# A change to a kernel

A Trainium2 kernel in raw Bass. Each change is traced through the code before it is run; then its result is given, and at the end why.

## The inputs

From the reference program:

~~~python
D_MODEL = 1024
BATCH = 1
SEQ = 1024
DEPTH = 1
DEC_BATCH = 8
DEC_SEQ = 8
PAST_LEN = 1024
PAGE_SIZE = 128
DIL_GROUPS = ((128, 1), (512, 4), (2048, 16))
N_GROUPS = 3
N_SLOTS = 8
HEAD_DIM = 64
ATT_W = N_GROUPS * N_SLOTS * HEAD_DIM
ATT_OUT = N_SLOTS * HEAD_DIM
ROPE_THETA = 10000.0
BAND_BLOCK = 128
D_CONV = D_MODEL
CONV_WIDTH = 3
PEER_HEADS = 8
PEER_N_KEYS = 128
PEER_N_EXPERTS = PEER_N_KEYS * PEER_N_KEYS
PEER_D_KEY = 256
PEER_TOPK = 16
PEER_CHUNK = 128
LN_EPS = 1e-5
DEEPNORM_ALPHA = (2.0 * DEPTH) ** 0.25
DEEPNORM_BETA = (8.0 * DEPTH) ** -0.25
N_IN = 3 * ATT_W + 3 * D_CONV + 2 * D_MODEL
NEG_INF = -1e30
kernel_name = "dilated_conv_peer_hybrid_step"
~~~

The reference program's inputs, by name, type and shape:

~~~text
x_prompt: float32 [1, 1024, 1024]
x_sample: float32 [8, 8, 1024]
cache_kv_w128: float32 [1, 8, 128, 2, 8, 64]
cache_kv_w512: float32 [1, 8, 512, 2, 8, 64]
cache_kv_w2048: float32 [1, 8, 1024, 2, 8, 64]
state_conv: float32 [1, 8, 2, 1024]
w_in: float32 [1, 1024, 9728]
conv_w: float32 [1, 3, 1024]
w_branch_attn: float32 [1, 512, 1024]
w_branch_conv: float32 [1, 1024, 1024]
w_out: float32 [1, 1024, 1024]
ln1_g: float32 [1, 1024]
ln1_b: float32 [1, 1024]
peer_w_q: float32 [1, 1024, 2048]
peer_keys_1: float32 [1, 128, 128]
peer_keys_2: float32 [1, 128, 128]
peer_u: float32 [1, 16384, 1024]
peer_v: float32 [1, 16384, 1024]
ln2_g: float32 [1, 1024]
ln2_b: float32 [1, 1024]
~~~

## The kernel

This version passes the check below. Parts that the changes do not touch are left out, as marked.

~~~python
import math
from contextlib import ExitStack
from dataclasses import dataclass
import numpy as np
import concourse.bass as bass
from concourse import mybir
from concourse.alu_op_type import AluOpType as ALU
ACT = mybir.ActivationFunctionType
F32 = mybir.dt.float32
F32R = mybir.dt.float32r
BF16 = mybir.dt.bfloat16
U32 = mybir.dt.uint32
AX = mybir.AxisListType
P = 128
D = 1024
KD = D // P
SEQ = 1024
DB, DS = 8, 8
NS = DB * DS
T = SEQ + NS
NT = (T + P - 1) // P
PT = SEQ // P
SLOTS, HD, NG = 8, 64, 3
AW = SLOTS * HD
ATT_W = NG * AW
SP = SLOTS // 2
# ... lines 27 to 31 left out
HEADS, KEYS, TOPK = 8, 128, 16
NEG = -1e30
LOW = -3.0e38
C_CONV = 3 * ATT_W
GTILES = 4
TA = GTILES * P
TB = T - TA
# ... lines 39 to 43 left out
NSTEP = NROW + HB * TAIL
# ... lines 45 to 55 left out
LATE = Half("B", GTILES, NT - GTILES, TA, TB, ((0, TB // 2), (TB // 2, TB // 2)), SEQ - TA)
def x_at(k, part, kk, t):
    half = EARLY if t < GTILES else LATE
# ... lines 59 to 62 left out
def split3(pe, out, lh, ll, rh, rl, first, last):
    pe.matmul(out, lh, rh, start=first, stop=False)
    pe.matmul(out, lh, rl, start=False, stop=False)
    return pe.matmul(out, ll, rh, start=False, stop=last)
def prompt_attn(nc, io, k):
    W3 = NG * P
    NC = 4
# ... lines 70 to 73 left out
    NU = len(units)
# ... lines 75 to 83 left out
        kind, where, _ = units[u]
# ... lines 85 to 88 left out
        kind, where, _ = units[u]
# ... lines 90 to 93 left out
    with ExitStack() as c:
        def sb(n, s, d=F32):
            return c.enter_context(nc.sbuf_tensor(n, s, d))
        def sem(n):
            return nc.alloc_semaphore(n)
        raw = sb("w_raw", [P, 2, 4, W3])
# ... lines 100 to 111 left out
        S = sb("S", [P, SR, 512])
# ... lines 113 to 115 left out
        ps = c.enter_context(nc.psum_tensor("a_ps", [P, 8, 512], F32))
        raw_in = [sem(f"raw_in{b}") for b in range(2)]
# ... lines 118 to 144 left out
        w_view = io["w_in"][0][:, :3 * ATT_W].rearrange("(f k p) (r g s c) -> r s f k p g c", f=2, k=4, r=3, g=NG, s=SP)
# ... lines 146 to 154 left out
        def _(sp):
            def load_half(s, ri, f):
                for kk in range(4):
                    sp.dma_start(raw[:, f, kk].rearrange("p (g c) -> p g c", g=NG),
                                 w_view[ORDER[ri], s, f, kk]).then_inc(raw_in[f], 16)
# ... lines 160 to 183 left out
            for s in range(SP):
# ... lines 185 to 206 left out
                sp.wait_ge(p_ready, s * NU + NN)
# ... lines 208 to 210 left out
                sp.wait_ge(p_ready, s * NU + NU)
# ... lines 212 to 222 left out
        def _(act):
            def split_half(s, ri, f):
                act.wait_ge(raw_in[f], (s * 3 + ri + 1) * 64)
                act.activation(parts(ri)[:, 0, 4 * f:4 * f + 4], raw[:, f], ACT.Copy).then_inc(w_hi_done, 1)
            def split_w(s, ri):
                for f in range(2):
                    split_half(s, ri, f)
            def split_x(t):
                act.wait_ge(x_in[t], 16)
                act.activation(x_at(k, "h", slice(None), t), x_raw(t), ACT.Copy).then_inc(x_hi, 1)
            def split_piece(s, x):
                if x % 4 == 0:
                    act.wait_ge(raw_in[x // 4], (s * 3 + 1) * 64)
# ... lines 236 to 238 left out
            def copy_turn(s, ri, t):
# ... lines 240 to 243 left out
                if s >= 1 and t == 0 and ri == 1:
                    act.wait_ge(o_kept, s * NU)
# ... lines 246 to 249 left out
            def exp(s, u):
# ... lines 251 to 253 left out
                act.wait_ge(s_free, s * NU + u + 1)
                act.activation(S[:, u % SR, :n], S[:, u % SR, :n], ACT.Exp, bias=st[:, 0:1], scale=-1.0,
                               accum_out=st[:, 1:2]).then_inc(p_ready, 1)
            def copy_probs(s, u):
                n = len(key_blocks(u)) * P
                act.wait_ge(pt_ready, s * NU + u + 1)
                if u >= 2:
                    act.wait_ge(o_ready, s * NU + u - 1)
# ... lines 262 to 299 left out
        def _(dve):
            def split_half(s, ri, f):
                dve.wait_ge(w_hi_done, (s * 3 + ri) * 2 + f + 1)
                hi, lo = (parts(ri)[:, w, 4 * f:4 * f + 4] for w in range(2))
                dve.tensor_tensor(lo, raw[:, f], hi.bitcast(F32), ALU.subtract).then_inc(w_lo_done, 1)
            def split_w(s, ri):
                for f in range(2):
                    split_half(s, ri, f)
# ... lines 308 to 336 left out
            def mask_scores(s, u):
# ... lines 338 to 340 left out
                dve.wait_ge(s_ready, s * NU + u + 1)
                if u >= SR:
                    dve.wait_ge(pt_ready, s * NU + u - SR + 1)
                dve.tensor_tensor_reduce(S[:, u % SR, :n], ps[:, s_bank(s, u), :n], mask[:, at:at + n], -SCALE, -LOW,
                                         ALU.add, ALU.min, st[:, 0:1]).then_inc(s_free, 1)
            def keep_out(s, u):
                kind, where, h = units[u]
                dst = O[:, 0, where] if kind == "N" else O[:, 1, r_tile(where)]
                dve.wait_ge(o_ready, s * NU + u + 1)
# ... lines 350 to 375 left out
            for s in range(SP):
# ... lines 377 to 379 left out
                for t in range(NT):
# ... lines 381 to 386 left out
                    if t == NT - 3:
                        split_w(s, 1)
                dve.wait_ge(consts, 64)
                for ri in (1, 2):
                    for t in range(NT if ri == 1 else PT):
# ... lines 392 to 396 left out
                        if t == 2 and ri == 1:
                            split_w(s, 2)
                mask_scores(s, 1)
                mask_scores(s, 2)
                for u in range(1, NU):
                    if u + 2 < NU:
# ... lines 403 to 408 left out
                keep_out(s, NU - 1)
            combine(SP - 1)
        @block.tensor
        def _(pe):
            def project(s, ri, t, rows=range(KD)):
# ... lines 414 to 416 left out
                for kk in rows:
                    m = split3(pe, ps[:n, z_bank(s, ri, t), :W3], x_at(k, "h", kk, t), x_at(k, "l", kk, t),
                               parts(ri)[:, 0, kk], parts(ri)[:, 1, kk], kk == 0, kk == KD - 1)
                if rows[-1] == KD - 1:
# ... lines 421 to 432 left out
            def scores(s, u):
                kind, where, _ = units[u]
                for x in (u, u + 1):
                    if x >= SR:
                        pe.wait_ge(s_free, s * NU + x - SR + 1)
# ... lines 438 to 443 left out
                for x, (g, j) in enumerate(blocks):
                    for h in range(2):
                        rows = slice(h * HD, (h + 1) * HD)
                        m = pe.matmul(ps[:, s_bank(s, u + h), x * P:(x + 1) * P], qT[rows, g, q * P:(q + 1) * P],
                                      kT[rows, g, j * P:(j + 1) * P], start=True, stop=True)
                        if x == len(blocks) - 1:
                            m.then_inc(s_ready, 1)
            def turn_probs(s, u):
                pe.wait_ge(p_ready, s * NU + u + 1)
                if u >= 2:
                    pe.wait_ge(pt_done, s * NU + u - 1)
# ... lines 455 to 457 left out
            def weigh_values(s, u):
                h = units[u][2]
                blocks = key_blocks(u)
                pe.wait_ge(pt_done, s * NU + u + 1)
                if u >= 2:
                    pe.wait_ge(o_kept, s * NU + u - 1)
# ... lines 464 to 480 left out
            for s in range(SP):
                if s >= 1:
                    pe.wait_ge(s_free, s * NU)
# ... lines 484 to 504 left out
                for u in range(2, NU):
# ... lines 506 to 508 left out
                    if u % 2 == 0 and u + 2 < NU:
                        scores(s, u + 2)
                    weigh_values(s, u - 1)
                weigh_values(s, NU - 1)
# ... lines 513 to 549 left out
def row_step(dve, k, y):
    s, x = divmod(y, HB)
# ... lines 552 to 559 left out
def row_gelus(act, k, y0, y1):
    for y in range(y0, y1):
        s, x = divmod(y, HB)
# ... lines 563 to 574 left out
def spread(y0, total, weights):
    return [y0 + total * sum(weights[:i]) // sum(weights) for i in range(len(weights) + 1)]
PREV_KEPT = (120, 504, 1016)
PIECES = [[(2, 4, 0)], [(2, 4, 1)], [(2, 4, 2)], [(2, 4, 3), (0, 1, 0)], [(1, 1, 0)]]
def load_branch(sp, k, io, j):
    wa, wc = (io[n][0].rearrange("(k p) (j c) -> j p k c", p=P, c=P) for n in ("w_branch_attn", "w_branch_conv"))
    sp.dma_start(k["r_raw"][:, :SP], wa[j]).then_inc(k["r_raw_in"], 16)
    sp.dma_start(k["r_raw"][:, SP:], wc[j]).then_inc(k["r_raw_in"], 16)
# ... lines 583 to 595 stand in the diff
        def sem(n):
            return nc.alloc_semaphore(n + half.name)
        raw = sb("c_raw", [P, RR, KD, P])
        wh, wl = sb("c_wh", [P, RW, KD, P], F32R), sb("c_wl", [P, RW, KD, P], F32R)
        rows_in_sb, cs = sb("cs_rows", [CS, D]), sb("cs", [P, KD, CS])
        ci, z = sb("ci", [P, N]), sb("z", [P, N])
        up, us = sb("u_prompt", [P, 2 + PR]), sb("u_sample", [P, DB, 2 + DS])
# ... lines 603 to 605 left out
        ps = c.enter_context(nc.psum_tensor("c_ps" + half.name, [P, 8, 512], F32))
        raw_in = [sem(f"c_raw_in{b}") for b in range(RR)]
        w_hi, w_lo = sem("c_w_hi"), sem("c_w_lo")
        z_ready = sem("c_z_ready")
        z_act, z_dve = sem("z_act"), sem("z_dve")
        gate_out = [sem(f"gate_out{x}") for x in range(2)]
        rows_in, cs_ready, cs_done = sem("rows_in"), sem("cs_ready"), sem("cs_done")
        last_ready, last_done, last_out = sem("last_ready"), sem("last_done"), sem("last_out")
# ... lines 614 to 624 stand in the diff
            return [y.rearrange("b r w s2 e -> b (r w s2 e)").rearrange("b (x n) -> b x n", x=parts)[b:b + 1, x]
                    .rearrange("o (e n) -> (o e) n", e=16) for y in (io[f"o_kv{g}_sample"][0, :, :n], old)]
        @block.sync
        def _(sp):
            def load(n):
                if n >= NQ:
                    return
# ... lines 632 to 640 stand in the diff
                sp.dma_start(io["s_gate"][x][j][:, half.lo:half.lo + N], gate[:, x]).then_inc(gate_out[x], 16)
            load(0)
            sp.dma_start(rows_in_sb[:NST], io["state_conv"][0].rearrange("b t d -> (b t) d")).then_inc(rows_in, 16)
            sp.dma_start(rows_in_sb[NST:], io["conv_w"][0]).then_inc(rows_in, 16)
            load(1)
            load(2)
            if half is LATE:
# ... lines 648 to 651 left out
            for n in range(NQ):
                store_gate(n)
                load(n + 5)
                if n == NQ // 2:
                    load_branch(sp, k, io, 0)
                if half is EARLY:
                    for piece in PIECES[n % NU]:
                        sp.dma_start(*cache_piece(*piece, n // NU)).then_inc(k["cache_moved"], 16)
            if half is LATE:
                sp.wait_ge(last_done, 2)
                sp.dma_start(io["o_conv_prompt"][0, 0], urows[:2]).then_inc(last_out, 16)
# ... lines 663 to 669 stand in the diff
                for r in range(y0 + rows + RING):
                    fetch_rows(pool, k, io, r)
        @block.scalar
        def _(act):
            act.wait_ge(cs_ready, 1)
            act.activation(cs[:], ps[:, 7, :KD * CS].rearrange("p (j s) -> p j s", j=KD), ACT.Copy).then_inc(cs_done, 1)
            def split(n):
                act.wait_ge(raw_in[n % RR], 16 * (n // RR + 1))
                if n >= RW:
                    act.wait_ge(z_ready, NC * (n - RW + 1))
                act.activation(wh[:, n % RW], raw[:, n % RR], ACT.Copy).then_inc(w_hi, 1)
            for n in range(RW - 1):
                split(n)
# ... lines 683 to 696 stand in the diff
                row_gelus(act, k, at_row[n], at_row[n + 1])
            if half is LATE:
                act.wait_ge(last_ready, 1)
# ... lines 700 to 702 left out
        def _(dve):
            def split(n):
                dve.wait_ge(w_hi, n + 1)
                dve.tensor_tensor(wl[:, n % RW], raw[:, n % RR], wh[:, n % RW].bitcast(F32), ALU.subtract).then_inc(w_lo, 1)
            def weigh_inputs(n, j):
                if half is EARLY:
# ... lines 709 to 713 left out
                evacuated(dve, n - 1, NC - 1)
                for x, (a, w) in enumerate(half.chunks):
# ... lines 716 to 719 left out
                    if w0 < w:
                        o = dve.tensor_tensor(us[:, :, 2:], src[:, w0:w].rearrange("p (b t) -> p b t", b=DB),
                                              ci[:, PR:].rearrange("p (b t) -> p b t", b=DB), ALU.mult)
                    o.then_inc(z_dve, 1)
                dve.drain()
            def taps(j):
                tap = [cs[:, j, NST + x:NST + x + 1] for x in range(3)]
                dve.tensor_scalar(z[:, :PR], up[:, 0:PR], tap[0], None, ALU.mult)
                if NSM:
                    zs = z[:, PR:].rearrange("p (b t) -> p b t", b=DB)
# ... lines 730 to 737 left out
                if half is EARLY:
# ... lines 739 to 743 left out
            def keep_conv(n, j):
                for x, (a, w) in enumerate(half.chunks):
                    dve.wait_ge(z_ready, NC * n + x + 1)
                    dve.tensor_tensor(z[:, a:a + w], ps[:, (n % RP) * NC + x, :w], z[:, a:a + w],
                                      ALU.mult).then_inc(z_dve, 1)
# ... lines 749 to 753 left out
            for n in range(RW - 1):
                split(n)
            dve.wait_ge(cs_done, 1)
# ... lines 757 to 763 stand in the diff
                if m == 2:
                    keep_conv(n, j)
                for y in range(at_row[n], at_row[n + 1]):
                    row_step(dve, k, y)
        @block.tensor
        def _(pe):
# ... lines 770 to 773 left out
            for n in range(NQ):
                pe.wait_ge(w_lo, n + 1)
                for x, (a, w) in enumerate(half.chunks):
                    if n >= RP:
                        evacuated(pe, n - RP, x)
                    for kk in range(KD):
                        o = split3(pe, ps[:, (n % RP) * NC + x, :w], wh[:, n % RW, kk], wl[:, n % RW, kk],
# ... lines 781 to 783 left out
            if half is LATE:
# ... lines 785 to 789 left out
def branches(nc, io, k, half, y0, rows):
    KW = SP + KD
    NC, N = len(half.chunks), half.n
    at_row = spread(y0, rows, [1] * KD)
    with ExitStack() as c:
        def sb(n, s, d=F32):
            return c.enter_context(nc.sbuf_tensor(n + half.name, s, d))
        def sem(n):
            return nc.alloc_semaphore(n + half.name)
        raw, raw_in = k["r_raw"], k["r_raw_in"]
        if half is EARLY:
            sb("r_out_gap", [P, k["rows_words"] - 2 * KD * TA - KW * P])
        sb("r_out_place", [P, KD, D])
        wh, wl = sb("r_wh", [P, 2, KW, P], F32R), sb("r_wl", [P, 2, KW, P], F32R)
# ... lines 804 to 806 left out
        ps = c.enter_context(nc.psum_tensor("r_ps" + half.name, [P, 8, 512], F32))
        att_in, att_hi, att_lo = sem("r_att_in"), sem("r_att_hi"), sem("r_att_lo")
        w_hi, w_lo = sem("r_w_hi"), sem("r_w_lo")
        br_ready, br_done = sem("br_ready"), sem("br_done")
        gate_in = [sem(f"r_gate_in{x}") for x in range(2)]
        block = c.enter_context(nc.Block(no_gpsimd_drain=half is LATE))
        cols = slice(half.lo, half.lo + N)
# ... lines 814 to 816 left out
        def _(sp):
            def load_w(j):
                if j >= KD:
                    return
                sp.wait_ge(w_lo, j)
                load_branch(sp, k, io, j)
            def load_gate(j):
# ... lines 824 to 827 left out
                sp.dma_start(gate[:, j % 2], io["s_gate"].rearrange("a j p n -> j p a n")[j][:, :, cols]).then_inc(gate_in[j % 2], 16)
            for s in range(SP):
                sp.dma_start(gate[:, s // 2, s % 2], io["s_att"][s][:, cols]).then_inc(att_in, 16)
            load_w(1)
# ... lines 832 to 834 left out
            for j in range(KD):
                load_w(j + 2)
# ... lines 837 to 839 left out
        def _(pool):
            if half is LATE:
                for r in range(y0 + RING, y0 + rows + RING):
                    fetch_rows(pool, k, io, r)
        @block.scalar
        def _(act):
            def split(j):
                act.wait_ge(raw_in, 32 * (j + 1))
                if j >= 2:
                    act.wait_ge(br_ready, NC * (j - 1))
                act.activation(wh[:, j % 2], raw[:], ACT.Copy).then_inc(w_hi, 1)
# ... lines 851 to 854 left out
            for j in range(KD):
                if j + 1 < KD:
                    split(j + 1)
                row_gelus(act, k, at_row[j], at_row[j + 1])
        @block.vector
        def _(dve):
            def split(j):
                dve.wait_ge(w_hi, j + 1)
                dve.tensor_tensor(wl[:, j % 2], raw[:], wh[:, j % 2].bitcast(F32), ALU.subtract).then_inc(w_lo, 1)
# ... lines 864 to 878 left out
            for j in range(KD):
# ... lines 880 to 882 left out
                for y in range(at_row[j], at_row[j + 1]):
                    row_step(dve, k, y)
        @block.tensor
        def _(pe):
            for j in range(KD):
                x = j % 2
                pe.wait_ge(w_lo, j + 1)
                for y, (a, w) in enumerate(half.chunks):
                    if j >= 2:
                        pe.wait_ge(br_done, NC * (j - 2) + y + 1)
                    for kk in range(KD):
                        split3(pe, ps[:, banks(j, 1) + y, :w], wh[:, x, SP + kk], wl[:, x, SP + kk],
                               k["cvh"][:, kk, a:a + w], k["cvl"][:, kk, a:a + w], kk == 0, kk == KD - 1)
                pe.wait_ge(att_lo, SP)
                for y, (a, w) in enumerate(half.chunks):
                    for kk in range(SP):
                        o = split3(pe, ps[:, banks(j, 0) + y, :w], wh[:, x, kk], wl[:, x, kk], atth[:, kk, a:a + w],
# ... lines 900 to 905 left out
        def sem(n):
            return nc.alloc_semaphore(f"{name}_{n}")
# ... lines 908 to 941 left out
def mix_ln1(nc, io, k, half, y0, rows):
    TL = half.tiles
    at_row = spread(y0, rows, [1] * TL)
    with ExitStack() as c:
        def sb(n, s, d=F32):
            return c.enter_context(nc.sbuf_tensor(n + half.name, s, d))
        def sem(n):
            return nc.alloc_semaphore(n + half.name)
        if half is EARLY:
# ... lines 951 to 956 left out
            wl = sb("o_wl", [P, KD, D], F32R)
            wh = sb("o_wh", [P, KD, D], F32R)
        else:
            wh = sb("o_wh", [P, KD, D], F32R)
            sb("w_out_gap", [P, 2 * KD * TB + (SP + KD) * P - KD * D])
            wl = sb("o_wl", [P, KD, D], F32R)
# ... lines 963 to 967 left out
        ps = c.enter_context(nc.psum_tensor("m_ps" + half.name, [P, 2, 2, D], F32))
        wraw_in = k["o_in"]
        w_hi, w_lo = sem("o_w_hi"), sem("o_w_lo")
# ... lines 971 to 975 left out
        block = c.enter_context(nc.Block(no_gpsimd_drain=half is LATE))
# ... lines 977 to 994 left out
        def _(act):
# ... lines 996 to 1003 left out
            for kk in range(KD):
                act.wait_ge(wraw_in[kk], 16 * (1 if half is EARLY else 2))
                act.activation(wh[:, kk], wraw[:, kk], ACT.Copy).then_inc(w_hi, 1)
# ... lines 1007 to 1012 left out
            for i in range(TL):
# ... lines 1014 to 1018 left out
                row_gelus(act, k, at_row[i], at_row[i + 1])
            turned(TL - 1)
        @block.vector
        def _(dve):
            N.start(dve)
            def split(i):
                x, n = i % 2, n_of(i)
                dve.wait_ge(m_hi, i + 1)
                for part in range(2):
                    rng = slice(part * KD // 2, (part + 1) * KD // 2)
# ... lines 1029 to 1031 left out
            for kk in range(KD):
                dve.wait_ge(w_hi, kk + 1)
                dve.tensor_tensor(wl[:, kk], wraw[:, kk], wh[:, kk].bitcast(F32), ALU.subtract).then_inc(w_lo, 1)
            def turned(i):
                n = n_of(i)
                cols = slice(i * P, i * P + n)
# ... lines 1038 to 1040 left out
            for i in range(TL):
# ... lines 1042 to 1055 left out
                for y in range(at_row[i], at_row[i + 1]):
# ... lines 1057 to 1059 left out
        def _(pool):
            for i in range(TL):
# ... lines 1062 to 1065 left out
                for r in range(at_row[i] + RING, at_row[i + 1] + RING):
# ... lines 1067 to 1070 left out
        def _(pe):
# ... lines 1072 to 1079 left out
            for i in range(TL):
# ... lines 1081 to 1084 left out
                for a in range(2):
                    for kk in range(KD):
                        if i == a == 0:
                            pe.wait_ge(w_lo, kk + 1)
                        m = split3(pe, ps[:n, 0, x, a * 512:(a + 1) * 512], mh[:, x, kk, :n], ml[:, x, kk, :n],
                                   wh[:, kk, a * 512:(a + 1) * 512], wl[:, kk, a * 512:(a + 1) * 512],
# ... lines 1091 to 1095 left out
def retrieve_early(nc, io, k):
    half = EARLY
    K = TOPK
    TL, N = half.tiles, half.n
    A, B = 4, 4
    NCAND = A * K + (K - A) * B
    CT = 9
    NEW = NG * DS
    W = CT * P + NEW
    COL = [0] + [P + NEW + P * j for j in range(CT - 1)]
    G = 32
    QB_AT, SC_AT = 6, 7
    S0 = 512 - P - NEW
    O0 = 2 * SP * NEW
    with ExitStack() as c:
        def sb(n, s, d=F32):
            return c.enter_context(nc.sbuf_tensor(n, s, d))
        def sem(n):
            return nc.alloc_semaphore(n)
        KT, V = sb("KT", [P, SP, W]), sb("cache_v", [P, CT, AW])
        S = sb("Ss", [P, W])
# ... lines 1117 to 1121 left out
        raw = sb("q_rawA", [P, 2, KD, P])
        wh, wl = sb("q_whA", [P, 2, KD, P], F32R), sb("q_wlA", [P, 2, KD, P], F32R)
# ... lines 1124 to 1144 left out
        ps = c.enter_context(nc.psum_tensor("q_psA", [P, 8, 512], F32))
# ... lines 1146 to 1148 left out
        raw_in = [sem(f"qA_raw_in{x}") for x in range(2)]
        w_hi, w_lo = sem("qA_w_hi"), sem("qA_w_lo")
        q_ready, q_hi, q_lo = sem("qA_ready"), sem("qA_hi"), sem("qA_lo")
        s_ready, s_copied = sem("qA_s_ready"), sem("qA_s_copied")
        topped, e_ready, e_done = sem("toppedA"), sem("e_readyA"), sem("e_doneA")
        hot_free, one_ready, pos_ready = sem("hot_freeA"), sem("one_readyA"), sem("pos_readyA")
        dist_ready, hot_ready, looked_up = sem("dist_readyA"), sem("hot_readyA"), sem("looked_upA")
        new_in, keys_in, values_in = sem("new_in"), sem("keys_in"), sem("values_in")
        st_ready, st_done = sem("st_ready"), sem("st_done")
        ss_ready, sm_ready, p_exp = sem("ss_ready"), sem("ssm_ready"), sem("sp_exp")
# ... lines 1159 to 1173 stand in the diff
                for w in range(2):
                    sp.dma_start(new[:, w], io["s_qkv"][w, :, b]).then_inc(new_in, 16)
            def load_keys(b):
                if b >= 1:
                    sp.wait_ge(ss_ready, b)
                sp.dma_start(KT[:, :, :P], io["cache_kT"][b][:, :, :P]).then_inc(keys_in, 16)
                sp.dma_start(KT[:, :, P + NEW:], io["cache_kT"][b][:, :, P:]).then_inc(keys_in, 16)
# ... lines 1181 to 1185 left out
            load_w(0, 0)
            sp.dma_start(keys[:, 0], io["peer_keys_1"][0]).then_inc(consts, 16)
            sp.dma_start(keys[:, 1], io["peer_keys_2"][0]).then_inc(consts, 16)
            load_w(0, 1)
            load_new(0)
            sp.dma_start(count[:], io["c_count"][:, :K]).then_inc(consts, 16)
# ... lines 1192 to 1211 stand in the diff
                    act.wait_ge(q_ready, 2 * (h - 1) + x + 1)
                act.activation(wh[:, x], raw[:, x], ACT.Copy).then_inc(w_hi, 1)
            def query(h, x):
                act.wait_ge(q_ready, 2 * h + x + 1)
# ... lines 1216 to 1219 left out
                act.activation(qf[:], ps[:, QB_AT], ACT.Copy)
                act.activation(qh[:, x], ps[:, QB_AT], ACT.Copy).then_inc(q_hi, 1)
            def scores(h):
                if h >= 2:
                    act.wait_ge(topped, h - 1)
                for x in range(2):
                    act.wait_ge(s_ready, 2 * h + x + 1)
                    act.activation(s1[:, h % 2, x], ps[:, SC_AT].rearrange("p (t n) -> p t n", n=P),
                                   ACT.Copy).then_inc(s_copied, 1)
# ... lines 1229 to 1236 left out
            def copy_queries(b):
# ... lines 1238 to 1241 left out
                for h in range(2):
                    rng = slice(h * HD, (h + 1) * HD)
# ... lines 1244 to 1246 left out
                act.activation(KT[:, :, P:P + NEW], st[:, 1], ACT.Copy).then_inc(st_done, 1)
            def exp(b):
                act.wait_ge(sm_ready, b + 1)
# ... lines 1250 to 1265 left out
            def keep(b):
                act.wait_ge(o_turned, b + 1)
                for h in range(2):
                    rng = slice(h * HD, (h + 1) * HD)
# ... lines 1270 to 1275 stand in the diff
            act.activation(kh[:], ps[:, SC_AT, :2 * P].rearrange("p (x n) -> p x n", x=2), ACT.Copy).then_inc(keys_hi, 1)
            act.wait_ge(q_zero, 1)
            act.wait_ge(one_ready, 1)
            copy_queries(0)
            for i in range(HEADS + 1):
# ... lines 1281 to 1283 left out
                if i < HEADS:
                    query(i, 0)
                    split_w(i + 1, 0)
                if i >= 1:
                    copy_probs(i - 1)
                if i >= 2:
                    one_hot(i - 2, 1)
# ... lines 1291 to 1298 stand in the diff
                    scores(i)
                    exp(i)
                if i >= 1:
                    keep(i - 1)
# ... lines 1303 to 1312 stand in the diff
            def query(h, x):
                pool.wait_ge(q_hi, 2 * h + x + 1)
                pool.tensor_tensor(ql[:, x], qf[:], qh[:, x].bitcast(F32), ALU.subtract).then_inc(q_lo, 1)
# ... lines 1316 to 1332 left out
            split_w(0, 0)
            split_w(0, 1)
            pool.wait_ge(consts, 48)
            for i in range(HEADS + 1):
                if i >= 2:
                    distances(i - 2)
                for x in range(2):
                    if i < HEADS:
                        query(i, x)
# ... lines 1342 to 1347 stand in the diff
        @block.vector
        def _(dve):
            for b in (v, ix, sc, pos):
                dve.memset(b[:], 0)
            dve.wait_ge(keys_hi, 1)
            dve.tensor_tensor(kl[:], ps[:, SC_AT, :2 * P].rearrange("p (x n) -> p x n", x=2), kh[:].bitcast(F32),
# ... lines 1354 to 1364 left out
            def rank(h, x):
                dve.wait_ge(s_copied, 2 * h + x + 1)
# ... lines 1367 to 1369 left out
            def pairs(h):
                p = h % 2
                for row, rows, cols, at in ((0, A, K, 0), (A, K - A, B, A * K)):
                    m = dve.tensor_tensor(cand[:, :, at:at + rows * cols].rearrange("p t (a b) -> p t a b", b=cols),
                                          v[:, 0, :, row:row + rows].unsqueeze(3).to_broadcast([P, TL, rows, cols]),
                                          v[:, 1, :, :cols].unsqueeze(2).to_broadcast([P, TL, rows, cols]), ALU.add)
# ... lines 1376 to 1413 left out
            def mask_scores(b):
# ... lines 1415 to 1420 left out
                dve.tensor_scalar(nm[:], mx[:], -1.0, None, ALU.mult).then_inc(sm_ready, 1)
            dve.wait_ge(mask_in, 16)
            for i in range(HEADS + 1):
# ... lines 1424 to 1426 left out
                if i < DB:
# ... lines 1428 to 1433 left out
            finish(HEADS - 1)
# ... lines 1435 to 1441 left out
        def _(pe):
            ident = k["ident"]
            def query(h, x):
                pe.wait_ge(w_lo, 2 * h + x + 1)
                if 2 * h + x >= 1:
                    pe.wait_ge(q_hi, 2 * h + x)
                for kk in range(KD):
                    m = split3(pe, ps[:, QB_AT], wh[:, x, kk], wl[:, x, kk], hh[:, kk], hl[:, kk], kk == 0, kk == KD - 1)
                m.then_inc(q_ready, 1)
            def key_scores(h):
                for x in range(2):
                    pe.wait_ge(q_lo, 2 * h + x + 1)
                    if 2 * h + x >= 1:
                        pe.wait_ge(s_copied, 2 * h + x)
                    else:
                        pe.wait_ge(keys_lo, 1)
                    for t in range(TL):
                        cols = slice(t * P, (t + 1) * P)
                        m = split3(pe, ps[:, SC_AT, cols], qh[:, x, cols], ql[:, x, cols], kh[:, x], kl[:, x], True, True)
                    m.then_inc(s_ready, 1)
            def turn(b):
                pe.wait_ge(new_in, 32 * (b + 1))
                if b >= 1:
                    pe.wait_ge(st_done, b)
                    pe.wait_ge(sm_ready, b)
# ... lines 1467 to 1471 left out
            def scores(b):
                pe.wait_ge(st_done, b + 1)
                pe.wait_ge(keys_in, 32 * (b + 1))
                if b >= 1:
                    pe.wait_ge(sm_ready, b)
# ... lines 1477 to 1479 left out
                for g, at, w in pieces:
                    for s in range(SP):
                        m = pe.matmul(flat[s * G:(s + 1) * G, S0 + at:S0 + at + w], QB[:, g, s * G:(s + 1) * G],
                                      KT[:, s, at:at + w], start=True, stop=True)
# ... lines 1484 to 1493 left out
            def weigh_values(b):
# ... lines 1495 to 1498 left out
                for j in range(CT + 1):
                    for s in range(SP):
                        cols = slice(s * P, (s + 1) * P)
# ... lines 1502 to 1505 left out
            def turn_out(b):
                pe.wait_ge(o_copied, b + 1)
                pe.wait_ge(st_done, min(b + 3, DB))
                pe.wait_ge(sm_ready, min(b + 2, DB))
# ... lines 1510 to 1515 stand in the diff
            m.then_inc(keys_turned, 1)
            turn(0)
# ... lines 1518 to 1525 stand in the diff
                if i >= 1:
                    weigh_values(i - 1)
                if i + 1 < DB:
                    turn(i + 1)
                if i < HEADS:
# ... lines 1531 to 1536 stand in the diff
    NC = len(half.chunks)
    TL, N = half.tiles, half.n
    FULL = half.prompt // P
    NU = 2 * HEADS
    with ExitStack() as c:
        def sb(n, s, d=F32):
            return c.enter_context(nc.sbuf_tensor(n + half.name, s, d))
        def sem(n):
            return nc.alloc_semaphore(n + half.name)
        raw = sb("q_raw", [P, 2, KD, P])
        wh, wl = sb("q_wh", [P, 2, KD, P], F32R), sb("q_wl", [P, 2, KD, P], F32R)
# ... lines 1548 to 1554 left out
        A, B = 4, 4
# ... lines 1556 to 1566 left out
        uh, ul = (x[:].rearrange("p x k c -> p x (k c)") for x in (wh, wl))
        uraw, u_in, made = k["u_raw"], k["u_in"], k["acc"]
        CW = N // 2
        ps = c.enter_context(nc.psum_tensor("q_ps" + half.name, [P, 8, 512], F32))
        consts = sem("q_consts")
        keys_turned, keys_hi, keys_lo = sem("keys_turned"), sem("keys_hi"), sem("keys_lo")
        raw_in = [sem(f"q_raw_in{x}") for x in range(2)]
        w_hi, w_lo = sem("q_w_hi"), sem("q_w_lo")
        q_ready = sem("q_ready")
        q_hi, q_lo = sem("q_hi"), sem("q_lo")
        s_ready = sem("q_s_ready")
        s_copied = sem("q_s_copied")
# ... lines 1579 to 1589 left out
        def over_heads(eng, query, choose, first_blocks):
            query(0, 0, True)
            query(1, 1, True)
            with eng.Fori(0, (HEADS - 4) // 2) as q:
# ... lines 1594 to 1596 left out
            for i in (HEADS - 2, HEADS - 1):
                query(i, i % 2, i < HEADS - 1)
                if i == HEADS - 1:
# ... lines 1600 to 1602 left out
            choose(HEADS - 2, 0)
            first_blocks(2)
            choose(HEADS - 1, 1)
            first_blocks(3)
        w_view = io["peer_w_q"][0].rearrange("(k p) (h x c) -> x h p k c", p=P, x=2, c=P)
        @block.sync
        def _(sp):
# ... lines 1610 to 1612 left out
            with sp.Fori(0, HEADS) as h:
                for x in range(2):
                    sp.wait_ge(w_lo, h * 2 + (x + 1))
                    sp.dma_start(raw[:, x], w_view[x, h]).then_inc(raw_in[x], 16)
# ... lines 1617 to 1621 left out
        def _(act):
            act.sem_inc(s_copied, 1)
            act.sem_inc(q_hi, NC)
            act.wait_ge(keys_turned, 1)
            act.activation(kh[:], ps[:, 7, :2 * P].rearrange("p (x n) -> p x n", x=2), ACT.Copy).then_inc(keys_hi, 1)
            def split_w(h, x):
                act.wait_ge(raw_in[x], (h + 1) * 16)
                act.activation(wh[:, x], raw[:, x], ACT.Copy).then_inc(w_hi, 1)
            def queries(h, more=True):
                for x in range(2):
                    for y, (a, w) in enumerate(half.chunks):
                        act.wait_ge(q_ready, h * (2 * NC) + (x * NC + y + 1 + 2 * NC))
# ... lines 1634 to 1636 left out
                        act.activation(qh[:, x, a:a + w], ps[:, y, :w], ACT.Copy).then_inc(q_hi, 1)
                    if more:
                        split_w(h + 1, x)
            def scores(h, p):
                act.wait_ge(topped, h + 1)
                for x in range(2):
                    act.wait_ge(s_ready, h * 2 + (x + 3))
                    m = act.activation(s1[:, p, x, :FULL], ps[:, 3].rearrange("p (t n) -> p t n", n=P), ACT.Copy)
                    if half is LATE:
                        m = act.activation(s1[:NS, p, x, FULL], ps[:NS, 4, :P], ACT.Copy)
                    m.then_inc(s_copied, 1)
# ... lines 1648 to 1674 left out
            for x in range(2):
                split_w(0, x)
# ... lines 1677 to 1679 left out
        def _(pool):
            pool.sem_inc(w_lo, 2)
            pool.sem_inc(q_lo, NC)
            pool.memset(one[:], 1.0).then_inc(one_ready, 1)
            def split_w(h, x):
                pool.wait_ge(w_hi, h * 2 + (x + 1))
                pool.tensor_tensor(wl[:, x], raw[:, x], wh[:, x].bitcast(F32), ALU.subtract).then_inc(w_lo, 1)
            def queries(h, more=True):
                for x in range(2):
                    for y, (a, w) in enumerate(half.chunks):
                        pool.wait_ge(q_hi, h * (2 * NC) + (x * NC + y + 1 + NC))
                        pool.tensor_tensor(ql[:, x, a:a + w], qf[:, a:a + w], qh[:, x, a:a + w].bitcast(F32),
                                           ALU.subtract).then_inc(q_lo, 1)
                    if more:
                        split_w(h + 1, x)
# ... lines 1695 to 1714 left out
            for x in range(2):
                split_w(0, x)
            over_heads(pool, lambda i, p, more: queries(i, more), look_up, first_blocks)
        @block.vector
        def _(dve):
# ... lines 1720 to 1737 left out
            def top(h, p):
                dve.wait_ge(s_copied, h * 2 + 3)
# ... lines 1740 to 1788 left out
        def _(pe):
            pe.sem_inc(q_ready, 2 * NC)
# ... lines 1791 to 1796 left out
            with pe.Fori(0, HEADS) as h:
                for x in range(2):
                    pe.wait_ge(w_lo, h * 2 + (x + 3))
                    for y, (a, w) in enumerate(half.chunks):
                        pe.wait_ge(q_hi, h * (2 * NC) + (x * NC + y + 1))
# ... lines 1802 to 1804 left out
                        m.then_inc(q_ready, 1)
                for x in range(2):
                    pe.wait_ge(q_lo, h * (2 * NC) + ((x + 2) * NC))
                    pe.wait_ge(s_copied, h * 2 + (x + 1))
# ... lines 1809 to 1813 left out
            for e in range(FIRST):
# ... lines 1815 to 1817 left out
                for y in range(2):
                    for kk in range(KD):
                        cols, toks = slice(kk * P, (kk + 1) * P), slice(y * CW, (y + 1) * CW)
# ... lines 1821 to 1834 left out
        def sem(n):
            return nc.alloc_semaphore(n)
# ... lines 1837 to 1841 left out
        ps = c.enter_context(nc.psum_tensor("g_ps", [P, 8, 512], F32))
# ... lines 1843 to 1918 left out
def experts(nc, io, k, y0):
    GE = 8
    NGE = KEYS // GE
    NSL = 2 * KD
    NPAIR = KEYS // 2
    NB = TB // GB
    CW = TB // 2
    CS = GE + 2
    VR, VS = 4, 3
    at_row = spread(y0, NSTEP - y0, [1] * GE + ([3] * NSL + [5] * GE) * (NGE - 1) + [3] * NSL)
    with ExitStack() as c:
        def sb(n, s, d=F32):
            return c.enter_context(nc.sbuf_tensor(n, s, d))
        def sem(n):
            return nc.alloc_semaphore(n)
# ... lines 1934 to 1941 left out
        ps = c.enter_context(nc.psum_tensor("e_ps", [P, 8, 512], F32))
# ... lines 1943 to 2061 left out
        def _(dve):
# ... lines 2063 to 2092 left out
            def rows(slot):
# ... lines 2094 to 2164 left out
        def sem(n):
            return nc.alloc_semaphore(n)
# ... lines 2167 to 2171 left out
        ps = c.enter_context(nc.psum_tensor("f_ps", [P, NY, D], F32))
# ... lines 2173 to 2249 left out
def program(nc, io, phases=99):
    def scratch(name, shape):
        io[name] = nc.dram_tensor(name, shape, F32).ap()
# ... lines 2253 to 2260 left out
    with ExitStack() as c:
# ... lines 2262 to 2288 left out
        with ExitStack() as early:
            early.enter_context(nc.sbuf_tensor("before_w_out_B", [P, words + 2 * KD * TB + (SP + KD) * P], F32))
            k["w_out"]["B"] = early.enter_context(nc.sbuf_tensor("w_out_B", [P, KD, D], F32))
# ... lines 2292 to 2298 left out
        def mixed(half, y0, rows):
            with ExitStack() as conv:
                for n in ("cvh", "cvl"):
                    k[n] = conv.enter_context(nc.sbuf_tensor(n + half.name, [P, KD, half.n], F32R))
                k["r_raw"] = conv.enter_context(nc.sbuf_tensor("r_raw" + half.name, [P, SP + KD, P], F32))
                k["r_raw_in"] = nc.alloc_semaphore("r_raw_in" + half.name)
# ... lines 2305 to 2321 left out
        y0 = [sum(counts[:i]) for i in range(len(counts) + 1)]
# ... lines 2323 to 2334 left out
        with nc.Block() as block:
            @block.scalar
            def _(act):
                act.wait_ge(k["cache_moved"], 16 * 6 * DB)
# ... lines 2339 to 2376 left out
def kernel(**inputs):
# ... lines 2378 to 2382 left out
    arrays, io = {}, {}
# ... lines 2384 to 2386 left out
        io[name] = nc.dram_tensor(f"in_{name}_dram", a.shape, _mybir.dt.from_np(a.dtype), kind="ExternalInput").ap()
# ... lines 2388 to 2390 left out
    conv_tiles = _np.asarray(inputs["w_in"])[0][:, C_CONV:].reshape(KD, P, 5, KD, P).transpose(2, 3, 1, 0, 4)
    conv_tiles = _np.ascontiguousarray(conv_tiles).reshape(5, KD, P, D)
# ... lines 2393 to 2405 left out
        io[name] = nc.dram_tensor(f"in_{name}_dram", a.shape, _mybir.dt.from_np(a.dtype), kind="ExternalInput").ap()
    for name, shape in _OUTS:
        io[name] = nc.dram_tensor(f"out_{name}_dram", shape, _mybir.dt.float32, kind="ExternalOutput").ap()
# ... lines 2409 to 2411 left out
~~~

## The check

Each version is built for the chip and then run in the instruction-level simulator with its race detector on. The run must end, and the outputs must be finite and agree with the reference within bounds. A version can fail by a data race, a semaphore race, a deadlock, NaN or inf, wrong values, a read of memory that it has not written, or a refusal by the build. The simulator fills memory that was never written with NaN and refuses most reads of bytes that still belong to an earlier tile. The race detector takes semaphore waits and drains, with what follows from them, as order. Queue order serves between TensorE's matmuls and transposes, except in the row-tile case below; on another engine it does not order a compute instruction's write after an earlier compute instruction's read, whatever the distance. It also counts as data races, when nothing orders them, two engines on one PSUM bank and 32-partition quadrant, reads included; two matmuls from different row tiles of one tiling mode into one bank and quadrant; and two Pool instructions in which different Q7 cores both read or both write the same 16 partitions, the cores being counted from each operand's start partition. A wait on an engine's compute instruction covers its earlier compute instructions. Most reads of SBUF or PSUM bytes last written under another tensor's name are refused, padding included.

## Change 1, to the kernel above

~~~diff
--- before.py
+++ after.py
@@ -583,13 +583,16 @@
 def merged_at(k, half, j):
     part, at = divmod(j, KD // 2)
     return k["m" + half.name + "hl"[part]][:, KD // 2 + at]
+GATED = 2
 def conv_gates(nc, io, k, half, y0, rows):
     UNITS = (0, 2, 1, 3, 4)
     NU, NC, N = len(UNITS), len(half.chunks), half.n
-    NQ = KD * NU
+    gated = GATED if half is LATE else 0
+    UNIT = [(j, m) for j in range(KD) for m in range(NU) if m < 3 or j >= gated]
+    NQ = len(UNIT)
     RR, RW, RP = 3, 3 if half is LATE else 2, 3
     PR, NSM = half.prompt, half.n - half.prompt
-    at_row = spread(y0, rows, [2, 0, 1, 2, 2] * KD)
+    at_row = spread(y0, rows, [(2, 0, 1, 2, 2)[m] for _, m in UNIT])
     with ExitStack() as c:
         def sb(n, s, d=F32):
             return c.enter_context(nc.sbuf_tensor(n + half.name, s, d))
@@ -614,11 +617,9 @@
         j_done = sem("j_done")
         block = c.enter_context(nc.Block(no_gpsimd_drain=half is LATE))
         def evacuated(eng, n, x):
-            j, m = divmod(n, NU)
-            if m in (1, 2):
-                eng.wait_ge(z_dve, (2 * j + m - 1) * NC + x + 1)
-            else:
-                eng.wait_ge(z_act, (3 * j + (0, 0, 0, 1, 2)[m]) * NC + x + 1)
+            on_dve = UNIT[n][1] in (1, 2)
+            before = sum((m in (1, 2)) == on_dve for _, m in UNIT[:n])
+            eng.wait_ge(z_dve if on_dve else z_act, before * NC + x + 1)
         def cache_piece(g, parts, x, b):
             n = PREV_KEPT[g]
             old = io[("cache_kv_w128", "cache_kv_w512", "cache_kv_w2048")[g]][0, :, DS:DS + n]
@@ -632,9 +633,9 @@
                 if n >= RR:
                     sp.wait_ge(w_lo, n - RR + 1)
                 sp.dma_start(raw[:, n % RR].rearrange("p k c -> p (k c)"),
-                             io["conv_tiles"][UNITS[n % NU]][n // NU]).then_inc(raw_in[n % RR], 16)
+                             io["conv_tiles"][UNITS[UNIT[n][1]]][UNIT[n][0]]).then_inc(raw_in[n % RR], 16)
             def store_gate(n):
-                j, x = n // NU, n % NU - 3
+                j, x = UNIT[n][0], UNIT[n][1] - 3
                 if x < 0:
                     return
                 evacuated(sp, n, NC - 1)
@@ -663,7 +664,7 @@
                 sp.dma_start(io["o_conv_sample"][0].rearrange("b t d -> (b t) d"), urows[2:]).then_inc(last_out, 16)
                 sp.wait_ge(last_out, 32)
             for x in range(2):
-                sp.wait_ge(gate_out[x], 16 * KD)
+                sp.wait_ge(gate_out[x], 16 * (KD - gated))
         @block.gpsimd
         def _(pool):
             if half is LATE:
@@ -683,14 +684,16 @@
             for n in range(NQ):
                 if n + RW - 1 < NQ:
                     split(n + RW - 1)
-                j, m = divmod(n, NU)
+                j, m = UNIT[n]
                 if m not in (1, 2):
-                    if m >= 3 and j >= 1:
-                        act.wait_ge(gate_out[m - 3], 16 * j)
+                    if m >= 3 and j > gated:
+                        act.wait_ge(gate_out[m - 3], 16 * (j - gated))
                     for x, (a, w) in enumerate(half.chunks):
                         act.wait_ge(z_ready, NC * n + x + 1)
                         src = ps[:, (n % RP) * NC + x, :w]
                         if m == 0:
+                            if j >= 1:
+                                evacuated(act, UNIT.index((j - 1, 1)), NC - 1)
                             act.activation(ci[:, a:a + w], src, ACT.Copy).then_inc(z_act, 1)
                         else:
                             act.activation(gate[:, m - 3, a:a + w], src, ACT.Sigmoid).then_inc(z_act, 1)
@@ -757,7 +760,7 @@
             for n in range(NQ):
                 if n + RW - 1 < NQ:
                     split(n + RW - 1)
-                j, m = divmod(n, NU)
+                j, m = UNIT[n]
                 if m == 1:
                     weigh_inputs(n, j)
                     taps(j)
@@ -1159,15 +1162,22 @@
         pt_ready, pt_done = sem("spt_ready"), sem("spt_done")
         pv_done, rden_ready = sem("pv_done"), sem("rden_ready")
         o_copied, o_turned, o_done = sem("so_copied"), sem("so_turned"), sem("so_done")
+        gate_copied, gate_out = sem("early_gate_copied"), sem("early_gate_out")
         out_sem, mask_in, q_zero = sem("b_out"), sem("b_mask_in"), sem("b_q_zero")
         block = c.enter_context(nc.Block())
+        TURNS = HEADS + GATED
+        def gate_banks(h, x):
+            return slice(1, 3) if x == 0 else slice(QB_AT, SC_AT + 1)
         w_view = io["peer_w_q"][0].rearrange("(k p) (h x c) -> x h p k c", p=P, x=2, c=P)
         @block.sync
         def _(sp):
             def load_w(h, x):
                 if h >= 1:
                     sp.wait_ge(w_lo, 2 * (h - 1) + x + 1)
-                sp.dma_start(raw[:, x], w_view[x, h]).then_inc(raw_in[x], 16)
+                if h < HEADS:
+                    sp.dma_start(raw[:, x], w_view[x, h]).then_inc(raw_in[x], 16)
+                else:
+                    sp.dma_start(raw[:, x].rearrange("p k c -> p (k c)"), io["conv_tiles"][3 + x][h - HEADS]).then_inc(raw_in[x], 16)
             def load_new(b):
                 if b >= 1:
                     sp.wait_ge(st_ready, b)
@@ -1192,20 +1202,26 @@
             load_keys(0)
             sp.dma_start(mask[:], io["c_mask_sample"]).then_inc(mask_in, 16)
             for i in range(HEADS):
-                if i + 1 < HEADS:
-                    for x in range(2):
-                        load_w(i + 1, x)
+                for x in range(2):
+                    load_w(i + 1, x)
                 if i + 1 < DB:
                     load_new(i + 1)
                     load_keys(i + 1)
                 load_values(i)
+            for x in range(2):
+                load_w(HEADS + 1, x)
             sp.wait_ge(o_done, DB)
             sp.dma_start(io["s_att"].rearrange("s p n -> p s n")[:, :, SEQ:], att[:]).then_inc(out_sem, 16)
+            for j in range(GATED):
+                for x in range(2):
+                    sp.wait_ge(gate_copied, 2 * j + x + 1)
+                    sp.dma_start(io["s_gate"][x][j][:, LATE.lo:LATE.lo + LATE.n], KT[:, 2 * j + x, :LATE.n]).then_inc(gate_out, 16)
             sp.wait_ge(out_sem, 16)
+            sp.wait_ge(gate_out, 16 * 2 * GATED)
         @block.scalar
         def _(act):
             def split_w(h, x):
-                if h >= HEADS:
+                if h >= TURNS:
                     return
                 act.wait_ge(raw_in[x], 16 * (h + 1))
                 if h >= 1:
@@ -1270,6 +1286,10 @@
                     o = ps[rng, 0, O0:O0 + P].rearrange("p (s n) -> p s n", n=G)[:, :, h * DS:(h + 1) * DS]
                     m = act.activation(att[rng, :, b * DS:(b + 1) * DS], o, ACT.Copy)
                 m.then_inc(o_done, 1)
+            def keep_gate(h, x):
+                act.wait_ge(q_ready, 2 * h + x + 1)
+                act.activation(KT[:, 2 * (h - HEADS) + x, :LATE.n].rearrange("p (y n) -> p y n", y=2),
+                               ps[:, gate_banks(h, x), :LATE.n // 2], ACT.Sigmoid).then_inc(gate_copied, 1)
             split_w(0, 0)
             split_w(0, 1)
             act.wait_ge(keys_turned, 1)
@@ -1291,8 +1311,14 @@
                 if i < HEADS:
                     query(i, 1)
                     split_w(i + 1, 1)
+                else:
+                    keep_gate(i, 0)
+                    split_w(i + 1, 0)
                 if i >= 1:
                     copy_out(i - 1)
+                if i == HEADS:
+                    keep_gate(i, 1)
+                    split_w(i + 1, 1)
                 if i + 1 < DB:
                     copy_queries(i + 1)
                 if i < HEADS:
@@ -1303,10 +1329,12 @@
             weights(HEADS - 1)
             for x in range(2):
                 one_hot(HEADS - 1, x)
+            for x in range(2):
+                keep_gate(HEADS + 1, x)
         @block.gpsimd
         def _(pool):
             def split_w(h, x):
-                if h >= HEADS:
+                if h >= TURNS:
                     return
                 pool.wait_ge(w_hi, 2 * h + x + 1)
                 pool.tensor_tensor(wl[:, x], raw[:, x], wh[:, x].bitcast(F32), ALU.subtract).then_inc(w_lo, 1)
@@ -1342,6 +1370,8 @@
                         split_w(i + 1, x)
                     if i >= 2:
                         look_up(i - 2, x)
+            for x in range(2):
+                split_w(HEADS + 1, x)
             distances(HEADS - 1)
             for x in range(2):
                 look_up(HEADS - 1, x)
@@ -1510,6 +1540,21 @@
                 if b >= 1:
                     pe.wait_ge(o_done, b)
                 pe.transpose(ps[:, 0, O0:O0 + P], O[:], ident[:]).then_inc(o_turned, 1)
+            def gate_unit(h, x):
+                pe.wait_ge(w_lo, 2 * h + x + 1)
+                if h > HEADS:
+                    pe.wait_ge(gate_copied, x + 1)
+                elif x == 0:
+                    pe.wait_ge(sm_ready, DB)
+                else:
+                    pe.wait_ge(q_hi, 2 * HEADS)
+                    pe.wait_ge(s_copied, 2 * HEADS)
+                for y in range(2):
+                    toks = slice(y * LATE.n // 2, (y + 1) * LATE.n // 2)
+                    for kk in range(KD):
+                        m = split3(pe, ps[:, gate_banks(h, x).start + y, :LATE.n // 2], wh[:, x, kk], wl[:, x, kk],
+                                   k["xBh"][:, kk, toks], k["xBl"][:, kk, toks], kk == 0, kk == KD - 1)
+                m.then_inc(q_ready, 1)
             pe.wait_ge(consts, 48)
             for x in range(2):
                 m = pe.transpose(ps[:, SC_AT, x * P:(x + 1) * P], keys[:, x], ident[:])
@@ -1518,8 +1563,12 @@
             for i in range(HEADS + 1):
                 if i < HEADS:
                     query(i, 0)
+                else:
+                    gate_unit(i, 0)
                 if i >= 1:
                     turn_probs(i - 1)
+                if i == HEADS:
+                    gate_unit(i, 1)
                 if i < DB:
                     scores(i)
                     query(i, 1)
@@ -1531,6 +1580,8 @@
                     key_scores(i)
                 if i >= 1:
                     turn_out(i - 1)
+            for x in range(2):
+                gate_unit(HEADS + 1, x)
 FIRST = 8
 def retrieve(nc, io, k, half):
     K = TOPK
~~~

### Trace

1. The diff in order.
- `conv_gates`: `UNIT`, `NQ` and `at_row` drop the two gate units for j < 2 when half is LATE.
- `evacuated`: counts `z_dve` or `z_act` from `UNIT`.
- `load` and `store_gate`: index through `UNIT`. The final `gate_out` wait is 16*(KD-gated).
- ACT: `gate_out` waits shift, and a new `z_dve` wait precedes writing `ci`. DVE: j, m come from `UNIT`.
- `retrieve_early`: two semaphores, `TURNS` = 10, `gate_banks` (1,2 or 6,7), and `load_w` for h = 8, 9 from `conv_tiles`.
- SP stores `KT` rows to `s_gate`. ACT gets `keep_gate`, Pool a late `split_w`, PE `gate_unit`.

2. Does `UNIT` keep EARLY as it was? gated is 0, so n = 5j+m. For m=1, `before` is 2j; for m=2, 2j+1; for m=0,3,4 it is 3j, 3j+1, 3j+2. These are the removed formulas. `PIECES[n % NU]` is used in EARLY only, where 5 per j still holds.

3. LATE: 3+3+6*5 = 36 units. n=0..5 are (0,0),(0,1),(0,2),(1,0),(1,1),(1,2), and n=6 is (2,0). PE at n=3 waits `evacuated(0)`: z_act ≥ x+1. At n=4 it waits z_dve ≥ x+1, and at n=5 unit (0,2): z_dve ≥ 2+x+1. At n=35, (7,4), it waits for n=32, (7,1): six complete j's and j=6 give 14 DVE units before it, so z_dve ≥ 28+x+1. DVE posts two per unit, so each target is reached.

4. Can ACT overwrite `ci` while DVE reads it? At n=3 PE has only waited for unit 0, so z_ready does not cover unit 1. The new line `evacuated(act, UNIT.index((j - 1, 1)), NC - 1)` gives index 1, z_dve ≥ 2. The last chunk's `us` multiply carries that increment, and the wait covers earlier DVE instructions.

5. Does that wait make a cycle? DVE at n=1 does `split(3)`, needing w_hi 4, which ACT posted at its n=1. ACT at n=3 has passed `row_gelus` for units 0 to 2. PE unit 1 needs w_lo 2. Both row loops use the same `at_row`, ending at y0+rows. No cycle appears.

6. Does removing units 3 and 4 expose DVE's own buffers? `weigh_inputs` ends in `dve.drain()`, so `z` reads of the previous j precede the new `taps` writes. For `up`, `taps(j)` reads come before `weigh_inputs(j+1)` writes, and z_ready at (j+1,1) no longer implies unit (j,2). A drain in `taps` or `keep_conv` would have to order it. The final tap's `z` must be visible to `keep_conv`, which itself starts only with a z_ready wait, and the lines between are left out. This remains a small doubt, not a shown fault.

7. Gate slots in LATE: the first gate is j=2, with no wait (j > 2 is false). j=3 waits 16, j=7 waits 80. Six stores per x give 96, equal to 16*(8-2).

8. The moved weights: `conv_tiles[3 + x][h - HEADS]` matches `UNITS[3]`=3 and `UNITS[4]`=4, rows [P, D] viewed as k,c. `load_w(8,0)` waits w_lo 15, Pool's last read of raw[:,0] for h=7; ACT's read precedes it through w_hi. `load_w(9,0)` waits 17, `load_w(9,1)` 18. raw_in reaches 160 per slot, with one load in flight on each.

9. Are splits done once? Pool's `split_w(i + 1, x)` is indented under `if i < HEADS`, so h=8 comes at i=7 and h=9 only after the loop. ACT does h=9 at i=8, in the else branch and the i == HEADS branch. w_hi and w_lo each reach 20. ACT's `split_w(9,0)` waits q_ready 17, which is `gate_unit(8,0)` complete, so neither wh nor wl is overwritten during a read.

10. PSUM. Scores occupy flat 360 to 1536, banks 0 to 2. `gate_unit(8,0)` writes banks 1 and 2 after sm_ready 8, the last DVE instruction of `mask_scores(7)`. Could `weigh_values(7)` or `turn_probs(7)` use those banks? In the older order `weigh_values(i-1)` follows `scores(i)` while DVE may still read banks 0 to 2. `turn_probs` bank lines are left out. `gate_unit(8,1)` writes banks 6 and 7 after q_hi 16 and s_copied 16, ACT's final reads of both. `gate_unit(9,x)` waits gate_copied x+1. Each output is 288 fp32 in one bank, with start on kk 0. The Trainium skill's PSUM page says `first_mm` clears the bank's bits, and no other group is open in the bank.

11. `KT` reuse: [P, 4, 1176], slots 0 to 3, 576 columns each. Last reader is `scores(7)` on PE. `keep_gate(8,0)` waits q_ready 17, a later PE matmul, so that read is covered; so are the key DMAs, which PE awaited through keys_in 256. ACT's `copy_queries(7)` write precedes by st_done and then PE. Each DMA waits gate_copied 1..4 in the order ACT posts them, and `gate_out` ≥ 64 ends the block. Operand shapes match: [P,2,288] on both sides.

12. Deadlock at the end. PE i=8: unit(8,0) needs w_lo 17, given by Pool at i=7; then `turn_probs(7)`, and unit(8,1) needs w_lo 18. ACT i=8, from `copy_probs(7)` on: `copy_probs(7)`, one_hot(6,1), keep_gate(8,0), split(9,0), copy_out(7), keep_gate(8,1), split(9,1), keep(7). `copy_out(7)` needs `weigh_values(7)`, which follows unit(8,1), and that needs nothing later from ACT. `turn_out(7)` stands before unit(9,0), so `keep(7)` passes. Pool finishes look_up(6,·), then needs w_hi 20; ACT posts it before weights(7) and before one_hot(7,·), the entry tied to distances(7). `finish(HEADS - 1)` lies after DVE's loop. No visible cycle.

13. Do the inputs exist at that time? `k["xBh"]` and `k["xBl"]` must hold LATE's x before LATE's `conv_gates`. Their definitions are left out, but LATE projects from them later. `s_att` sample columns are also written by this phase and read by `branches` LATE, so the `s_gate` columns are written before their reader. Two more semaphores count toward the 256 on the core, of which some are reserved; that total cannot be formed.

14. Weighing: no fault is met on the printed lines. The riskiest access is ACT's write of gates into `KT`, closed by `act.wait_ge(q_ready, 2 * h + x + 1)` behind `scores(7)` on PE. The next is `ci`, closed by the new `z_dve` wait. Remaining doubt lies in the left-out `taps` drains and bank assignments. The forecast is a pass.

Verdict before the run: it passes the check (chance of passing: 80 in 100).

### Result

The version passed the check.

## Why change 1 passed

A near version failed with a data race:

~~~text
RaceCondition: Single-core race (core 0)
WRITE(ciB) without proper synchronization with prior op READ(ciB) which is DVE instruction #1668, but this WRITE is only synchronized with DVE instructions through #1665.
Prior Instruction I-14092 : DVE TensorTensor wait:S[c_z_readyB]>=3 out=[dt.float32@u_promptB_set+2:[[514, 128], [1, 288]]] in=[dt.float32@c_psB_set+1024:[[4096, 128], [1, 288]], dt.float32@ciB_set:[[576, 128], [1, 288]]] op=AluOpType.mult  update:S[z_dveB]++1
Current Instruction I-13872 : ACT Activation wait:S[c_z_readyB]>=7 out=[dt.float32@ciB_set:[[576, 128], [1, 288]]] in=[dt.float32@c_psB_set:[[4096, 128], [1, 288]], 0, 1, 0] func=ActivationFunctionType.Copy  update:S[z_actB]++1
~~~

From that version to this one:

~~~diff
--- before.py
+++ after.py
@@ -693,4 +693,6 @@
                         src = ps[:, (n % RP) * NC + x, :w]
                         if m == 0:
+                            if j >= 1:
+                                evacuated(act, UNIT.index((j - 1, 1)), NC - 1)
                             act.activation(ci[:, a:a + w], src, ACT.Copy).then_inc(z_act, 1)
                         else:
~~~

The weakest place was `ci` in LATE. ACT fills it at m = 0 and DVE multiplies by it at m = 1. The change drops the gate units for j = 0 and 1, so unit (1,0) moves from n = 5 to n = 3. PE's `evacuated(pe, n - RP, x)` at n = 3 covers only unit 0, so `z_ready` tells ACT nothing about unit 1.

In the kernel before the change, n = 5 waited for unit 2. That is on `z_dve` after unit 1, so the multiply had finished.

The near version shows the gap. ACT's copy waits `c_z_readyB` >= 7 (2*3+0+1, n = 3) and races with the DVE multiply that waited >= 3 (2*1+0+1, n = 1) and read `ciB`. ACT was ordered with DVE only through #1665, while the read was #1668.

The added `evacuated(act, UNIT.index((j - 1, 1)), NC - 1)` closes it: for j = 1 the index is 1 and the wait is `z_dve` >= 2, posted by unit 1's last chunk. The deciding rule, that a write after another engine's read needs a semaphore path, comes from the check and the message. The Trainium skill's overview likewise calls unsynchronised concurrent access to one memory a real hazard.

On a chip. No chip run of this version is shown, and a pass in the simulator leaves that open.

The trace in hindsight. The forecast was right. Step 4 decided it: it saw that `z_ready` at n = 3 covers only unit 0 and computed the closing wait as z_dve ≥ 2. 

Step 6 left open `up` and `z` between `taps`, `keep_conv` and the next `weigh_inputs`. Step 10 left open whether `turn_probs(7)` and `weigh_values(7)` use banks 1 and 2. Step 13 left open who fills `xBh` and `xBl`. All three rested on left-out lines, and the pass settles them for the simulator only. Step 14 ranked `KT` above `ci`, although the near version failed at `ci`; `KT` without its wait was not run.

To carry over. When units are dropped from a software pipeline, recheck every single-buffered tensor whose reuse was ordered through the PSUM ring's distance: here `ci`, reused after three units instead of five with `RP` = 3.
